# A change to a kernel

A Trainium2 kernel in Tile. Each change is traced through the code before it is run; then its result is given, and at the end why.

## The inputs

From the reference program:

~~~python
D_MODEL = 1024
BATCH = 1
SEQ = 256
DEPTH = 1
MIX_WIDTH = D_MODEL
SGU_GROUPS = 4
SGU_CH = D_MODEL // 8
SGU_WIDTH = SGU_GROUPS * SGU_CH
CHUNK = 128
DIFF_HEADS = 4
DIFF_QK_DIM = D_MODEL // 16
DIFF_V_DIM = 2 * DIFF_QK_DIM
DIFF_QK_WIDTH = DIFF_HEADS * 2 * DIFF_QK_DIM
DIFF_WIDTH = DIFF_HEADS * DIFF_V_DIM
Q_BLOCK = 128
IN_WIDTH = 2 * SGU_WIDTH + 2 * DIFF_QK_WIDTH + DIFF_WIDTH
MEM_LEN = 256
MEM_HEADS = 4
MEM_HEAD_DIM = D_MODEL // MEM_HEADS
MEM_WIDTH = MEM_HEADS * MEM_HEAD_DIM
N_GROUPS = 4
EXPERTS_PER_GROUP = 8
N_EXPERTS = N_GROUPS * EXPERTS_PER_GROUP
TOP_K = 2
D_EXPERT = D_MODEL // 2
EXPERT_BLOCK = 128
RMS_EPS = 1e-6
LN_EPS = 1e-5
N_MIXERS = 2
ATT_HEADS = 8
ATT_HEAD_DIM = D_MODEL // ATT_HEADS
MOBA_BLOCK = 256
MOBA_TOPK = 3
MOBA_QUERY_CHUNK = 32
MLSTM_HEADS = 8
MLSTM_DV = D_MODEL // MLSTM_HEADS
MLSTM_DQK = MLSTM_DV // 2
MLSTM_CHUNK = 64
GATE_SOFTCAP = 15.0
D_FF = 4 * D_MODEL
N_ATTN_LAYERS = (DEPTH + N_MIXERS - 1) // N_MIXERS
def setup_inputs(seed=0):
    out = dict(first_inputs(seed))
    for name, value in second_inputs(seed + 1).items():
        if name != "x":
            out[name + "_2"] = value
    return out
def setup_inputs(seed=0):
    import zlib
    import numpy as np
    out = dict(_drawn_inputs(seed))
    spreads = {}
    factors = {'sgu_ln_b': 3.914,
     'lambda_k1': 4.558,
     'lambda_q2': 4.616,
     'norm_xq': 2.844,
     'norm_mem': 3.618,
     'b_router_group': 50.016,
     'b_router_expert': 30.916,
     'norm_ffn': 3.055}
    for name, (base, spread) in spreads.items():
        noise = np.random.default_rng([zlib.crc32(name.encode()), seed]).standard_normal(out[name].shape)
        drawn = base * np.exp(spread * noise) if base else spread * noise
        out[name] = __import__('jax').numpy.asarray(drawn.astype(out[name].dtype))
    for name, factor in factors.items():
        out[name] = (out[name] * factor).astype(out[name].dtype)
    return out
~~~

## The kernel

This version passes the check below. Parts that the changes do not touch are left out, as marked.

~~~python
from contextlib import ExitStack
import concourse.bass as bass
import concourse.tile as tile
from concourse import mybir
from concourse._compat import with_exitstack
from concourse.bass import ds
F32 = mybir.dt.float32
F32R = mybir.dt.float32r
BF = mybir.dt.bfloat16
I32 = mybir.dt.int32
U32 = mybir.dt.uint32
AF = mybir.ActivationFunctionType
OP = mybir.AluOpType
AX = mybir.AxisListType
NEG = -1.0e30
RMS_EPS = 1e-6
LN_EPS = 1e-5
MAGIC = float(0x5F3759DF)
LAMBDA_INIT = 0.8 - 0.6
CAP = 64
NE = 32
STRIDE = 256
RAW = 6
RAW2 = 2
SPL = 6
POOLQ = (1,)
S0, S1, S2, S3 = 2, 3, 3, 4
UNITS = (0, 1, 4, 5, 6, 7, 2, 3)
class K:
    def __init__(self, tc, I, out):
        self.tc = tc
        self.nc = tc.nc
        self.I = I
        self.out = out
        self.raw2 = None
        self.turn = 0
    def raw_tile(self):
        t = self.turn % (RAW + RAW2)
        self.turn += 1
        pool = self.raw if self.raw2 is None or t < RAW else self.raw2
        return pool.tile([128, 2048], F32, name="raw")
def bcast_rows(ap, n):
    return bass.AP(tensor=ap.tensor, offset=ap.offset, ap=[[0, 128], [1, n]])
C1, C2, C3, C4 = -0.49999818, 0.37500049, -0.31400037, 0.27413783
def rsqrt(k, v, n, scale=None):
    nc = k.nc
    seed = small(k, n, "rqi", dt=I32)
# ... lines 48 to 76 left out
class Chunk:
    def __init__(self, k, src, split=True):
        self.k = k
        a, n = src.shape[1:]
        self.raw, self.his, self.parts = [], [], []
        for h in range(2):
            raw = k.raw_tile()
            k.nc.sync.dma_start(raw.rearrange("p (a n) -> p a n", n=n), src[:, h * a // 2:(h + 1) * a // 2])
            self.raw.append(raw)
        if split:
            self.split()
    def quarter(self, i):
        return self.raw[i // 2][:, (i % 2) * 1024:(i % 2) * 1024 + 1024]
    def high(self):
        hi = self.k.whi.tile([128, 1024], F32R, name="whi")
        self.k.nc.scalar.activation(hi, self.quarter(len(self.his)), AF.Copy)
        self.his.append(hi)
        return len(self.his) == 4
    def low(self, eng=None):
        k, i = self.k, len(self.parts)
        lo = k.wlo.tile([128, 1024], F32R, name="wlo")
        eng = eng or (k.nc.gpsimd if i in POOLQ else k.nc.vector)
        eng.tensor_tensor(lo, self.quarter(i), self.his[i].bitcast(F32), op=OP.subtract)
        self.parts.append((self.his[i], lo))
        return i == 3
    def split(self):
        while not (self.high(), self.low())[1]:
            pass
        return self
    def unit(self, u):
        hi, lo = self.parts[u // 2]
        s = slice((u % 2) * 512, (u % 2) * 512 + 512)
        return hi[:, s], lo[:, s]
def cols(w, c0):
    return w[:, c0:c0 + 512].rearrange("(kt p) n -> p kt n", p=128)
def rows(w, r0):
    return w[r0:r0 + 512, :].rearrange("(ft p) n -> p ft n", p=128)
def tok(tb):
    return slice(tb * 128, tb * 128 + 128)
def half(n):
    return slice(n * 512, n * 512 + 512)
def mm3(nc, out, lhs, rhs, start, stop):
    (lh, ll), (rh, rl) = lhs, rhs
    nc.tensor.matmul(out, lh, rh, start=start, stop=False, skip_group_check=True)
    nc.tensor.matmul(out, lh, rl, start=False, stop=False, skip_group_check=True)
    nc.tensor.matmul(out, ll, rh, start=False, stop=stop, skip_group_check=True)
def token_major(k, xT, chunk, in_turn=False):
    xh, xl = xT
    ps = [k.acc.tile([128, 512], F32, name="acc") for _ in range(2)]
    order = [(kt, tb) for kt in UNITS for tb in range(2)]
    if in_turn:
        order.sort(key=lambda o: o[1])
    for kt, tb in order:
        t = tok(tb)
        mm3(k.nc, ps[tb], (xh[:, kt, t], xl[:, kt, t]), chunk.unit(kt), kt == UNITS[0], kt == UNITS[-1])
    return ps
def feature_major(k, xT, chunk, pool):
    xh, xl = xT
    for pair in range(2):
        ps = pool.tile([128, 2, 256], F32, name="acc" if pool is k.acc else "wk")
        for r in range(2):
            f = tok(2 * pair + r)
            for kt in UNITS:
                wh, wl = chunk.unit(kt)
                mm3(k.nc, ps[:, r], (wh[:, f], wl[:, f]), (xh[:, kt], xl[:, kt]),
                    kt == UNITS[0], kt == UNITS[-1])
        yield pair, ps
def load_gain(k, name):
    gb = k.pa.tile([128, 1024], F32, name="gb", bufs=2)
    src = k.I[name]
    k.nc.gpsimd.dma_start(gb, bcast_rows(src, 1024))
    return gb
def small(k, n, name, bufs=4, dt=F32):
    return k.sm.tile([128, n], dt, name=name if n <= 2 else name + "8", bufs=bufs if n <= 2 else 2)
def mean_sq(k, src, junk=None):
    m = small(k, 1, "ms", 8)
    if junk is None:
        junk = k.wk.tile([128, 512], F32, name="wk")
    k.nc.scalar.activation(junk, src, AF.Square, scale=1.0 / 32, accum_out=m)
    return m
def rms(k, parts):
    v = small(k, 1, "rv")
    if len(parts) == 1:
        k.nc.vector.tensor_scalar(v, parts[0], RMS_EPS, None, op0=OP.add)
    else:
        k.nc.vector.tensor_scalar(v, parts[0], parts[1], RMS_EPS, op0=OP.add, op1=OP.add)
    return rsqrt(k, v, 1)
def diagonal(k, r):
    diag = k.pa.tile([128, 128], F32, name="diag", bufs=2)
    k.nc.vector.tensor_scalar(diag, k.ident, r, None, op0=OP.mult)
    return diag
def split_T(k, y, xT, tb, r=None, halves=(0, 1)):
    nc = k.nc
    xh, xl = xT
    diag = k.ident if r is None else diagonal(k, r)
    for q in halves:
        ps = k.wk.tile([128, 4, 128], F32, name="wk")
        for j in range(4):
            nc.tensor.matmul(ps[:, j], y[:, tok(4 * q + j)], diag, start=True, stop=True)
        d = (slice(None), slice(4 * q, 4 * q + 4), tok(tb))
        nc.scalar.activation(xh[d], ps, AF.Copy)
        nc.vector.tensor_sub(xl[d], ps, xh[d].bitcast(F32))
def new_T(k):
    xh = k.pa.tile([128, 8, 256], F32R, name="hTh", bufs=2)
    xl = k.pa.tile([128, 8, 256], F32R, name="hTl", bufs=2)
    return xh, xl
def project_add(k, xT, w, gb, perm=False):
    nc, x = k.nc, k.x
    y = k.pa.tile([128, 2, 1024], F32, name="big8", bufs=1)
# ... lines 186 to 188 left out
        for tb, ps in enumerate(token_major(k, xT, c, in_turn=(n == 1))):
# ... lines 190 to 199 left out
def setup(k, const):
    nc, I = k.nc, k.I
    x = const.tile([128, 2, 1024], F32, name="x")
    for tb in range(2):
        nc.sync.dma_start(x[:, tb], I["x"][0, tok(tb), :])
    k.x = x
    ident = const.tile([128, 128], F32, name="ident")
    nc.gpsimd.memset(ident, 1.0)
    nc.gpsimd.affine_select(ident, ident, pattern=[[-1, 128]], compare_op=OP.is_equal, fill=0.0,
                            base=0, channel_multiplier=1)
    k.ident = ident
    di = k.pa.tile([128, 384], I32, name="gb", bufs=2)
    nc.gpsimd.iota(di[:, 0:128], pattern=[[1, 128]], base=0, channel_multiplier=-1)
    nc.gpsimd.iota(di[:, 128:384], pattern=[[1, 256]], base=-128, channel_multiplier=-1)
    dn = const.tile([128, 384], F32, name="dn")
    nc.vector.tensor_copy(dn, di)
    for c0 in (0, 256):
# ... lines 217 to 219 left out
def softmax_parts(k, s, n, p):
    nc = k.nc
    nm = small(k, n, "nm")
    nc.vector.tensor_reduce(nm, s, axis=AX.X, op=OP.max, negate=True)
    sm = small(k, n, "sme")
    for i in range(n):
        nc.scalar.activation(p[:, i], s[:, i], AF.Exp, bias=nm[:, i:i + 1],
                             accum_out=sm[:, i:i + 1])
    rs = small(k, n, "rs")
    nc.vector.reciprocal(rs, sm)
    return rs
def first_mixers(k):
    nc, tc, I = k.nc, k.tc, k.I
    x = k.x
    with ExitStack() as ctx:
        pb = ctx.enter_context(tc.tile_pool(name="pb", bufs=1))
        def a4(shape):
            return pb.tile(shape, F32, name="a4", bufs=7)
        def t2(shape):
            return pb.tile(shape, F32, name="t2", bufs=5)
        wi = I["w_in"][0]
        hT = new_T(k)
        y = k.pa.tile([128, 2, 1024], F32, name="big8", bufs=1)
        gmix = k.pa.tile([128, 1024], F32, name="gb", bufs=2)
        nc.sync.dma_start(gmix, bcast_rows(I["norm_mix"], 1024))
        for tb in range(2):
# ... lines 246 to 250 left out
        for tb, ps in enumerate(token_major(k, hT, c)):
# ... lines 252 to 254 left out
        for j, ps in feature_major(k, hT, c, k.acc):
            nc.scalar.activation(qT[:, 2 * j:2 * j + 2], ps, AF.Copy, scale=64 ** -0.5)
        gmem = k.pa.tile([128, 1024], F32, name="gb", bufs=2)
        nc.sync.dma_start(gmem, bcast_rows(I["norm_mem"], 1024))
        mem = k.pa.tile([128, 2, 1024], F32, name="big8", bufs=1)
# ... lines 260 to 263 left out
        subln = pb.tile([128, 1], F32, name="subln")
        nc.sync.dma_start(subln, I["diff_subln"].rearrange("o p -> p o"))
        lng = pb.tile([128, 512], F32, name="lng")
        nc.sync.dma_start(lng, bcast_rows(I["sgu_ln_g"], 512))
        lnb = pb.tile([128, 512], F32, name="lnb")
        nc.sync.dma_start(lnb, bcast_rows(I["sgu_ln_b"], 512))
        bs = pb.tile([128, 512], F32, name="bs")
# ... lines 271 to 275 left out
        for j, ps in feature_major(k, hT, c, k.acc):
# ... lines 277 to 279 left out
        ls = pb.tile([128, 2], F32, name="ls")
        nc.vector.tensor_reduce(ls, lt, axis=AX.X, op=OP.add)
        le = pb.tile([128, 2], F32, name="le")
        nc.scalar.activation(le, ls, AF.Exp)
        lam = pb.tile([128, 1], F32, name="lam")
# ... lines 285 to 288 left out
        for tb in range(2):
# ... lines 290 to 293 left out
        S = {}
        def diff_scores(h):
            s = pb.tile([128, 2, 384], F32, name="t3", bufs=2)
            S[h] = s
            for m in range(2):
                r = slice(m * 64, m * 64 + 64)
                sp = k.wk.tile([128, 384], F32, name="wk")
# ... lines 301 to 313 left out
        def diff_values(h):
            if not po:
                po.extend(k.acc.tile([128, 4, 128], F32, name="acc") for _ in range(2))
            p = S[h][:, 0]
            pt = k.wk.tile([128, 384], F32, name="wk")
# ... lines 319 to 329 left out
        for tb, ps in enumerate(token_major(k, hT, c)):
            nc.scalar.activation(val[:, tb], ps, AF.Copy)
        st = t2([128, 8, 6])
        mv = pb.tile([128, 8, 2], F32, name="mv")
# ... lines 334 to 344 left out
        for tb in range(2):
# ... lines 346 to 350 left out
        for j, ps in feature_major(k, hT, c, k.acc):
# ... lines 352 to 358 left out
        def mem_k(n):
            c = Chunk(k, cols(wkv, n * 512))
            t = a4([128, 4, 256])
            kmT.append(t)
            for j, ps in feature_major(k, mT, c, k.acc):
                nc.scalar.activation(t[:, 2 * j:2 * j + 2], ps, AF.Copy)
                yield
        for j, _ in enumerate(mem_k(0)):
            diff_values(2 + j)
        mh, ml = new_T(k)
        os, oss = [], pb.tile([128, 2, 4], F32, name="oss")
# ... lines 370 to 380 left out
        pw = k.wk.tile([128, 512], F32, name="wk")
# ... lines 382 to 385 left out
        for tb in range(2):
            t = tok(tb)
            sp = k.wk.tile([128, 4, 128], F32, name="wk")
# ... lines 389 to 395 left out
        for _ in mem_k(1):
            pass
        for qb in range(2):
            o = os[qb]
            nc.vector.tensor_mul(o, o, ro[:, qb * 4:qb * 4 + 4, None].to_broadcast([128, 4, 128]))
            pt = k.wk.tile([128, 4, 128], F32, name="wk")
# ... lines 402 to 407 left out
        def mem_v(n):
            c = Chunk(k, cols(wkv, 1024 + n * 512))
            t = a4([128, 2, 512])
            vm.append(t)
            for tb, ps in enumerate(token_major(k, mT, c)):
                nc.scalar.activation(t[:, tb], ps, AF.Copy)
        def mem_q(n, hq):
            c = Chunk(k, cols(I["w_q_mem"][0], n * 512))
            t = a4([128, 4, 256])
            qm.append(t)
            for j, ps in feature_major(k, hq, c, k.acc):
                nc.scalar.activation(t[:, 2 * j:2 * j + 2], ps, AF.Copy, scale=256 ** -0.5)
        y, parts = project_add(k, (mh, ml), I["w_out"][0], gxq)
        hq = new_T(k)
        for tb in range(2):
# ... lines 423 to 425 left out
        PR = {}
        def scores(h):
            for qb in range(2):
                sp = k.wk.tile([128, 1, 256], F32, name="wk")
                for d in range(2):
                    f = 2 * h + d
                    nc.tensor.matmul(sp[:, 0], qm[f // 4][:, f % 4, tok(qb)], kmT[f // 4][:, f % 4],
                                     start=(d == 0), stop=(d == 1))
                p = t2([128, 1, 256])
                rs = softmax_parts(k, sp, 1, p)
                nc.vector.tensor_scalar(p[:, 0], p[:, 0], rs, None, op0=OP.mult)
                PR[h, qb] = p
        oT = []
        def attend(h):
# ... lines 440 to 443 left out
            for qb in range(2):
                pt = k.wk.tile([128, 2, 128], F32, name="wk")
# ... lines 446 to 448 left out
            po = k.wk.tile([128, 2, 256], F32, name="wk")
# ... lines 450 to 467 left out
def route_tables(k, R):
    nc, I = k.nc, k.I
    mp = rp = R.mp
    wr = rp.tile([128, 8, 36], F32, name="wr")
    nc.gpsimd.dma_start(wr[:, :, 0:4], I["w_router_group"][0].rearrange("(kt p) n -> p kt n", p=128))
    nc.gpsimd.dma_start(wr[:, :, 4:36], I["w_router_expert"][0].rearrange("(kt p) n -> p kt n", p=128))
    gc = rp.tile([128, 8], F32, name="gc")
    nc.gpsimd.dma_start(gc, I["norm_ffn"].rearrange("o (kt p) -> p (o kt)", p=128))
    rb = rp.tile([128, 36], F32, name="rb")
    nc.gpsimd.dma_start(rb[:, 0:4], bcast_rows(I["b_router_group"], 4))
    nc.gpsimd.dma_start(rb[:, 4:36], bcast_rows(I["b_router_expert"], 32))
    ii = rp.tile([128, 2, 64], I32, name="ii")
    nc.gpsimd.iota(ii, pattern=[[STRIDE, 2], [1, 64]], base=0, channel_multiplier=0)
    R.iof = iof = mp.tile([128, 128], F32, name="iof")
    nc.vector.tensor_copy(iof, ii.rearrange("p a b -> p (a b)"))
    im = rp.tile([128, 2, 64], I32, name="ii")
    nc.gpsimd.iota(im, pattern=[[0, 2], [1, 64]], base=0, channel_multiplier=0)
    imod = rp.tile([128, 128], F32, name="imod")
    nc.vector.tensor_copy(imod, im.rearrange("p a b -> p (a b)"))
    ri = rp.tile([128, NE], I32, name="ri")
    nc.gpsimd.iota(ri[0:64], pattern=[[STRIDE, NE]], base=0, channel_multiplier=1)
    nc.gpsimd.iota(ri[64:128], pattern=[[STRIDE, NE]], base=0, channel_multiplier=1)
    R.rowid = rowid = mp.tile([128, NE], F32, name="rowid")
    nc.vector.tensor_copy(rowid, ri)
    gi = rp.tile([128, 16], I32, name="gi")
    nc.gpsimd.iota(gi, pattern=[[2 * STRIDE, 16]], base=0, channel_multiplier=0)
    gbase = rp.tile([128, 16], F32, name="gbase")
    nc.vector.tensor_copy(gbase, gi)
    R.fold = fold = mp.tile([128, 64], F32, name="fold")
    nc.vector.tensor_copy(fold[0:64], k.ident[0:64, 0:64])
    nc.vector.tensor_copy(fold[64:128], k.ident[64:128, 64:128])
    tri = rp.tile([128, 128], BF, name="tri")
# ... lines 500 to 502 left out
    ones = rp.tile([128, 128], BF, name="ones")
    nc.gpsimd.memset(ones, 1.0)
    R.tables = imod, gbase, tri, ones, wr, rb, gc
class Router:
    def __init__(self, k, R):
        self.k, self.R = k, R
        rp = R.mp
        self.hT = k.pa.tile([128, 8, 256], F32, name="hTl", bufs=2)
        self.gp = rp.tile([128, 2, 8], F32, name="gp")
        k.nc.vector.memset(self.gp, NEG)
        self.lg = rp.tile([128, 2, NE], F32, name="lg")
        self.g8 = rp.tile([128, 2, 8], F32, name="g8")
        self.gi8 = rp.tile([128, 2, 8], U32, name="gi8")
        self.e8 = rp.tile([128, 2, 8], F32, name="e8")
        self.oh = rp.tile([128, 2, 2, NE], F32, name="oh")
        self.pos = rp.tile([128, 2, 2], F32, name="pos")
        self.lp = [k.wk.tile([128, 36], F32, name="wk") for _ in range(2)]
    def gains(self):
        wr, rb, gc = self.R.tables[4:]
        self.k.nc.vector.tensor_mul(wr, wr, gc[:, :, None].to_broadcast([128, 8, 36]))
    def transposed(self, tb, n, copy):
        nc = self.k.nc
        ps = self.k.wk.tile([128, 4, 128], F32, name="wk")
        for j in range(4):
            nc.tensor.transpose(ps[:, j], self.k.x[:, tb, tok(4 * n + j)], self.k.ident)
        out = self.hT[:, 4 * n:4 * n + 4, tok(tb)]
        if copy is nc.scalar:
            copy.activation(out, ps, AF.Copy)
        else:
            copy.tensor_copy(out, ps)
    def logits(self, tb, n):
        wr = self.R.tables[4]
        for kt in range(4 * n, 4 * n + 4):
            self.k.nc.tensor.matmul(self.lp[tb], self.hT[:, kt, tok(tb)], wr[:, kt],
                                    start=(kt == 0), stop=(kt == 7))
    def groups(self, tb, r):
        nc, lp, rb, gp = self.k.nc, self.lp[tb], self.R.tables[5], self.gp
        nc.vector.scalar_tensor_tensor(gp[:, tb, 0:4], lp[:, 0:4], r, rb[:, 0:4],
                                       op0=OP.mult, op1=OP.add)
        nc.vector.scalar_tensor_tensor(self.lg[:, tb], lp[:, 4:36], r, rb[:, 4:36],
                                       op0=OP.mult, op1=OP.add)
        nc.vector.max(self.g8[:, tb], gp[:, tb])
        nc.vector.max_index(self.gi8[:, tb], self.g8[:, tb], gp[:, tb])
    def experts(self):
        nc, R, rp, oh = self.k.nc, self.R, self.R.mp, self.oh
        g1 = rp.tile([128, 2, 4], F32, name="g1")
        ep = rp.tile([128, 2, 4, 8], F32, name="ep")
        el = rp.tile([128, 2, 8], F32, name="el")
        ei = rp.tile([128, 2, 8], U32, name="ei")
        self.eid = eid = rp.tile([128, 2, 2], F32, name="eid")
# ... lines 553 to 559 left out
        for tb in range(2):
# ... lines 561 to 568 left out
        self.M = M = rp.tile([128, 2, NE], BF, name="M")
        nc.vector.tensor_add(M, oh[:, :, 0], oh[:, :, 1])
    def counts(self):
        nc, M = self.k.nc, self.M
        tri, ones = self.R.tables[2:4]
        self.pp = pp = self.k.wk.tile([128, 2, NE], F32, name="wk")
        nc.tensor.matmul(pp[:, 0], tri, M[:, 0], start=True, stop=True)
        nc.tensor.matmul(pp[:, 1], ones, M[:, 0], start=True, stop=False)
        nc.tensor.matmul(pp[:, 1], tri, M[:, 1], start=False, stop=True)
    def slots(self):
        nc, R = self.k.nc, self.R
        op = R.mp.tile([128, 4, NE], F32, name="op")
        R.sid = R.mp.tile([128, 2, 2], F32, name="sid")
        for i in range(4):
            tb, kk = divmod(i, 2)
            nc.vector.scalar_tensor_tensor(op[:, i], self.oh[:, tb, kk], 1.0, self.pp[:, tb], op0=OP.mult,
                                           op1=OP.mult, accum_out=self.pos[:, tb, kk:kk + 1])
        nc.vector.scalar_tensor_tensor(R.sid, self.eid, float(STRIDE), self.pos, op0=OP.mult, op1=OP.add)
    def slots_by_group(self):
        nc, R, gbase = self.k.nc, self.R, self.R.tables[1]
        for tb in range(2):
            nc.vector.tensor_tensor(R.sidm[:, tb], R.sid[:, tb, :, None].to_broadcast([128, 2, 16]),
                                    gbase[:, None, :].to_broadcast([128, 2, 16]), op=OP.subtract)
    def exps(self):
        nc, rp, gp, e8 = self.k.nc, self.R.mp, self.gp, self.e8
        gn = rp.tile([128, 2], F32, name="gn")
        nc.vector.tensor_scalar(gn, self.g8[:, :, 0], -1.0, None, op0=OP.mult)
        d = rp.tile([128, 2], F32, name="d")
        nc.vector.tensor_sub(d, e8[:, :, 1], e8[:, :, 0])
        ge = rp.tile([128, 2, 4], F32, name="ge")
        self.gs = gs = rp.tile([128, 2], F32, name="gs")
        for tb in range(2):
            nc.scalar.activation(ge[:, tb], gp[:, tb, 0:4], AF.Exp, bias=gn[:, tb:tb + 1],
                                 accum_out=gs[:, tb:tb + 1])
        self.ed = rp.tile([128, 2], F32, name="ed")
        nc.scalar.activation(self.ed, d, AF.Exp)
    def weights(self):
        nc, R, rp = self.k.nc, self.R, self.R.mp
        imod = R.tables[0]
        den = rp.tile([128, 2], F32, name="den")
        nc.vector.scalar_tensor_tensor(den, self.ed, 1.0, self.gs, op0=OP.add, op1=OP.mult)
        self.w = w = rp.tile([128, 2, 2], F32, name="w")
        nc.vector.reciprocal(w[:, :, 0], den)
        nc.vector.tensor_mul(w[:, :, 1], w[:, :, 0], self.ed)
        self.po = rp.tile([128, 4, 128], F32, name="usb", bufs=2)
# ... lines 614 to 616 left out
        self.wf = rp.tile([128, 4, NE], F32, name="wf")
        nc.vector.tensor_mul(self.wf, self.oh.rearrange("p t k e -> p (t k) e"),
                             w.rearrange("p t k -> p (t k)")[:, :, None].to_broadcast([128, 4, NE]))
    def row_weights(self):
        k, nc, R = self.k, self.k.nc, self.R
        pw = k.wk.tile([128, NE], F32, name="wk")
        for i in range(4):
            nc.tensor.matmul(pw, self.po[:, i], self.wf[:, i], start=(i == 0), stop=(i == 3))
        nc.vector.tensor_copy(R.wc, pw)
    def rows(self):
        k, nc, R = self.k, self.k.nc, self.R
        ps = k.wk.tile([128, 2, 256], F32, name="wk")
        for kk in range(2):
            for tb in range(2):
                nc.tensor.transpose(ps[:, kk, tok(tb)], R.sid[:, tb, kk:kk + 1].to_broadcast([128, 128]),
                                    k.ident)
        nc.vector.tensor_copy(R.P, ps)
    def overflow(self):
        k, nc, R, rp, oh = self.k, self.k.nc, self.R, self.R.mp, self.oh
        ov = rp.tile([128, 2, 2], F32, name="ov")
        nc.vector.tensor_scalar(ov, self.pos, float(CAP), None, op0=OP.is_ge)
        wo = rp.tile([128, 2, 2], F32, name="wo")
        nc.vector.tensor_mul(wo, self.w, ov)
        for tb in range(2):
            nc.vector.tensor_scalar(R.wov[:, tb], oh[:, tb, 0], wo[:, tb, 0:1], None, op0=OP.mult)
            nc.vector.scalar_tensor_tensor(R.wov[:, tb], oh[:, tb, 1], wo[:, tb, 1:2], R.wov[:, tb],
                                           op0=OP.mult, op1=OP.add)
        self.ovs = rp.tile([128, 1], F32, name="ovs")
        nc.vector.tensor_reduce(self.ovs, ov, axis=AX.XY, op=OP.add)
    def flag(self):
        k, nc, R = self.k, self.k.nc, self.R
        pf = k.wk.tile([1, 128], F32, name="wk")
        nc.tensor.transpose(pf, self.ovs, k.ident)
        ff = R.mp.tile([1, 1], F32, name="ff")
        nc.vector.tensor_reduce(ff, pf, axis=AX.X, op=OP.add)
        nc.vector.tensor_copy(R.flag, ff)
class Routing:
    pass
def moe(k, oT):
    nc, tc, I = k.nc, k.tc, k.I
    x = k.x
    wg, wu, wd = I["w_gate"][0], I["w_up"][0], I["w_down"][0]
    R = Routing()
    with ExitStack() as ctx:
        R.mp = mp = ctx.enter_context(tc.tile_pool(name="moe", bufs=1))
        R.rp = mp
        R.P = mp.tile([128, 2, 256], F32, name="P")
        R.sidm = mp.tile([128, 2, 2, 16], F32, name="sidm")
        R.wc = mp.tile([128, NE], F32, name="wc")
        R.wov = mp.tile([128, 2, NE], F32, name="wov")
        R.flag = mp.tile([1, 1], I32, name="flag")
        k.raw2 = R.raw2 = ctx.enter_context(tc.tile_pool(name="raw2", bufs=RAW2))
        k.turn = 0
        route_tables(k, R)
        gain = load_gain(k, "norm_ffn")
# ... lines 672 to 674 left out
        for tb, ps in enumerate(token_major(k, oT, c)):
            xs = x[:, tb, 0:512]
            nc.vector.tensor_add(xs, xs, ps)
            parts[tb].append(mean_sq(k, xs, mp.tile([128, 512], F32, name="usb", bufs=2)))
        last = Chunk(k, cols(w_o, 512))
        def load(e, kind):
            if kind < 2:
                src = (wg, wu)[kind][e].rearrange("(p kt) n -> p kt n", p=128)
            else:
                src = wd[e].rearrange("(p ft) n -> p ft n", p=128)
            return Chunk(k, src, split=False)
# ... lines 686 to 689 left out
        def load_ahead():
            while order and len(loaded) < (RAW + RAW2) // 2:
                c = order.pop(0)
                chunks[c] = load(*c)
                loaded.append(chunks[c])
        def his(n):
            for _ in range(n):
                load_ahead()
                if loaded:
                    lows.append(loaded[0])
                    if loaded[0].high():
                        loaded.pop(0)
        def los(n, eng=None):
            for c in lows[:n]:
                c.low(eng)
            del lows[:n]
        def split(n):
            for _ in range(n):
                his(1)
                los(1)
        XG = {}
        def one_hots(g):
            D = mp.tile([128, 2, 128], F32, name="D", bufs=2)
            for tb in range(2):
                s0, s1 = (R.sidm[:, tb, i, g:g + 1] if g else R.sid[:, tb, i:i + 1] for i in range(2))
                d0 = mp.tile([128, 128], F32, name="d0", bufs=2)
# ... lines 716 to 718 left out
                else:
                    d1 = mp.tile([128, 128], F32, name="d1", bufs=1)
# ... lines 721 to 723 left out
            xg = k.pa.tile([128, 2, 8, 2, 64], F32R, name="hTh", bufs=2)
            XG[g] = xg, D
        def gather(g, q):
            xg, D = XG[g]
            ps = k.wk.tile([128, 4, 128], F32, name="wk")
            for j in range(4):
                for tb in range(2):
                    nc.tensor.matmul(ps[:, j], R.h[:, tb, tok(4 * q + j)], D[:, tb],
                                     start=(tb == 0), stop=(tb == 1))
            src = ps.rearrange("p kt (e s) -> p e kt s", e=2)
            hi, lo = (xg[:, :, 4 * q:4 * q + 4, i] for i in range(2))
            nc.scalar.activation(hi, src, AF.Copy)
            nc.vector.tensor_sub(lo, src, hi.bitcast(F32))
        def gu(e, chunk, units=UNITS):
            ps = k.wk.tile([128, 512], F32, name="wk")
            xg = XG[e // 2][0]
            for kt in units:
                st = xg[:, e % 2, kt].rearrange("p h s -> p (h s)")
                for i, w in enumerate(chunk.unit(kt)):
                    nc.tensor.matmul(ps, st, w, start=(kt == units[0] and i == 0),
                                     stop=(kt == units[-1] and i == 1))
            return ps
        def scatter(e, dt, yh, yl):
            for tb in range(2):
                for n in range(2):
                    for i, y in enumerate((yh, yl)):
                        nc.tensor.matmul(macc[tb][n], dt[:, tok(tb)], y[:, half(n)], start=False,
                                         stop=(e == NE - 1 and i == 1), skip_group_check=True)
        gsb = {}
        def gate(e, n=0):
            ps = gu(e, chunks.pop((e, 0)), UNITS if e else range(8))
            split(n)
            g = mp.tile([128, 512], F32, name="gsb", bufs=2)
            nc.scalar.activation(g, ps, AF.Copy)
            gsb[e] = g
        q = Router(k, R)
        y = R.h = k.pa.tile([128, 2, 1024], F32, name="big8", bufs=1)
        acc = [k.acc.tile([128, 512], F32, name="acc") for _ in range(2)]
        def project(tb, units):
            xh, xl = oT
            for kt in units:
                mm3(nc, acc[tb], (xh[:, kt, tok(tb)], xl[:, kt, tok(tb)]), last.unit(kt),
                    kt == UNITS[0], kt == UNITS[-1])
        def add(tb):
            xs = x[:, tb, 512:1024]
            nc.vector.tensor_add(xs, xs, acc[tb])
            parts[tb].append(mean_sq(k, xs, mp.tile([128, 512], F32, name="usb", bufs=2)))
        def gained(tb, n):
            out = y[:, tb].rearrange("t (kt p) -> t p kt", kt=8)[:, n * 64:n * 64 + 64]
            xs, gs = (v[:, half(n)].rearrange("t (p kt) -> t p kt", kt=8) for v in (x[:, tb], gain))
            nc.gpsimd.tensor_tensor(out, xs, gs, op=OP.mult)
        def init(tb):
            for n in range(2):
                macc[tb].append(k.acc.tile([128, 512], F32, name="acc"))
                nc.tensor.matmul(macc[tb][n], k.ident, x[:, tb, half(n)], start=True, stop=False,
                                 skip_group_check=True)
        order_of = {nc.tensor.engine, nc.scalar.engine, nc.vector.engine, nc.gpsimd.engine}
        macc = [[], []]
# ... lines 782 to 831 left out
        pend = None
        with tc.manual_schedule(engines=order_of):
            for e in range(NE):
                ps = gu(e, chunks.pop((e, 1)))
                u = mp.tile([128, 512], F32, name="usb", bufs=2)
# ... lines 837 to 849 left out
                pt = k.wk.tile([128, 2, 4, 64], F32, name="wk")
                for i, t in enumerate((gsb[e], u)):
                    for f in range(4):
                        nc.tensor.matmul(pt[:, i, f], t[:, f:512:4], R.fold, start=True, stop=True)
                if e == NE - 1:
                    scatter(*pend)
                sg = mp.tile([128, 4, 64], F32, name="sg", bufs=2)
                nc.scalar.activation(sg, pt[:, 0], AF.Silu)
                a = mp.tile([128, 4, 64], F32, name="a", bufs=2)
                nc.vector.tensor_mul(a, sg, pt[:, 1])
                ahl = mp.tile([128, 4, 2, 64], F32R, name="ahl", bufs=2)
# ... lines 861 to 863 left out
                if g < NE // 2:
                    gather(g, e % 2)
                split(S2)
                if e + 1 < NE:
                    gate(e + 1)
                if e == 0:
                    q.row_weights()
                if e == 1:
                    q.flag()
                split(S3 - (e == NE - 2))
                c = chunks.pop((e, 2))
                py = [k.wk.tile([128, 512], F32, name="wk") for _ in range(2)]
                for u in UNITS:
                    f, n = divmod(u, 2)
                    st = ahl[:, f].rearrange("p a b -> p (a b)")
                    for i, w in enumerate(c.unit(u)):
                        nc.tensor.matmul(py[n], st, w, start=(u < 2 and i == 0),
                                         stop=(u in UNITS[-2:] and i == 1), skip_group_check=True)
                t0 = mp.tile([128, 2, 256], F32, name="t0", bufs=1)
                nc.gpsimd.tensor_scalar(t0, R.P, R.rowid[:, e:e + 1], None, op0=OP.is_equal)
                dt = mp.tile([128, 256], F32R, name="dt", bufs=2)
# ... lines 885 to 887 left out
                y8 = k.pa.tile([128, 2, 1024], F32R, name="hTl", bufs=2)
                yh, yl = y8[:, 0], y8[:, 1]
                for n in range(2):
                    s = half(n)
                    nc.scalar.activation(yh[:, s], py[n], AF.Copy, scale=R.wc[:, e:e + 1])
                    nc.vector.scalar_tensor_tensor(yl[:, s], py[n], R.wc[:, e:e + 1], yh[:, s].bitcast(F32),
                                                   op0=OP.mult, op1=OP.subtract)
                pend = (e, dt, yh, yl)
                if e == 3:
                    gf = load_gain(k, "norm_final")
                    g1 = load_gain(k, "norm_mix_pre_2")
                if e == 6:
                    nc.gpsimd.tensor_tensor(g1, g1, gf, op=OP.mult)
        scatter(*pend)
        k.raw2 = None
        wq = I["attn_w_qkv_2"][0]
        ahead = [Chunk(k, cols(wq, c0), split=(c0 == 0)) for c0 in (0, 1024, 2048)]
        spill(k, R, macc)
    return macc, gf, g1, ahead
def spill(k, R, macc):
    nc, tc, I = k.nc, k.tc, k.I
    n_over = nc.values_load(R.flag[0:1, 0:1], min_val=0, max_val=512)
    with tc.If(n_over > 0):
        hT = k.pa.tile([128, 8, 256], F32, name="hTl", bufs=2)
        for kt in range(8):
            ps = k.wk.tile([128, 256], F32, name="wk")
            for tb in range(2):
                nc.tensor.transpose(ps[:, tok(tb)], R.h[:, tb, tok(kt)], k.ident)
            nc.scalar.activation(hT[:, kt], ps, AF.Copy)
        with tc.For_i(0, NE, 1) as e:
            def half_load(name, j):
                w = R.raw2.tile([128, 2048], F32, name="raw")
                src = I[name][0][ds(e, 1)].rearrange("o (p a) n -> p (o a) n", p=128)
                a, n = src.shape[1:]
                nc.sync.dma_start(w.rearrange("p (a n) -> p a n", n=n), src[:, j * a // 2:(j + 1) * a // 2])
                return w
            pg = [[k.wk.tile([128, 512], F32, name="wk") for _ in range(2)] for _ in range(2)]
            for i, name in enumerate(("w_gate", "w_up")):
                for j in range(2):
                    w = half_load(name, j)
                    for kt in range(4):
                        for tb in range(2):
                            nc.tensor.matmul(pg[tb][i], hT[:, 4 * j + kt, tok(tb)], w[:, half(kt)],
                                             start=(j == 0 and kt == 0), stop=(j == 1 and kt == 3))
            aT = []
            for tb in range(2):
                a = R.mp.tile([128, 512], F32, name="gsb", bufs=2)
                nc.scalar.activation(a, pg[tb][0], AF.Silu)
                nc.vector.tensor_mul(a, a, pg[tb][1])
                pt = k.wk.tile([128, 4, 128], F32, name="wk")
                for f in range(4):
                    nc.tensor.transpose(pt[:, f], a[:, f:512:4], k.ident)
                t = R.mp.tile([128, 4, 128], F32, name="usb", bufs=2)
                nc.scalar.activation(t, pt, AF.Copy)
                aT.append(t)
            py = [[k.wk.tile([128, 512], F32, name="wk") for _ in range(2)] for _ in range(2)]
            for j in range(2):
                w = half_load("w_down", j)
                for f in range(2):
                    for tb in range(2):
                        for n in range(2):
                            nc.tensor.matmul(py[tb][n], aT[tb][:, 2 * j + f], w[:, half(2 * f + n)],
                                             start=(j == 0 and f == 0), stop=(j == 1 and f == 1))
            for tb in range(2):
                for n in range(2):
                    ys = R.mp.tile([128, 512], F32, name="gsb", bufs=2)
                    nc.vector.tensor_scalar(ys, py[tb][n], R.wov[:, tb, ds(e, 1)], None, op0=OP.mult)
                    nc.tensor.matmul(macc[tb][n], k.ident, ys, start=False, stop=True,
                                     skip_group_check=True)
def add_normed(k, acc, ug, gb, tb, s2):
    nc, x = k.nc, k.x
    s4 = small(k, 1, "s4")
    nc.vector.tensor_mul(s4, s2, s2)
    v = None
    for n in range(2):
        m = mean_sq(k, acc[n])
        nc.vector.tensor_mul(ug[:, half(n)], acc[n], gb[:, half(n)])
        v0, v = v, small(k, 1, "rv")
        nc.vector.tensor_scalar(v, m, s4, RMS_EPS if n == 0 else v0, op0=OP.mult, op1=OP.add)
    r = rsqrt(k, v, 1, s2)
    for n in range(2):
        s = half(n)
        nc.vector.scalar_tensor_tensor(x[:, tb, s], ug[:, s], r, x[:, tb, s], op0=OP.mult, op1=OP.add)
        yield n
def second(k, macc, gf, gG, ahead):
    nc, tc, I = k.nc, k.tc, k.I
    x = k.x
    with ExitStack() as ctx:
        p3 = ctx.enter_context(tc.tile_pool(name="p3", bufs=1))
        def a4(shape, dt=F32):
            return p3.tile(shape, dt, name="a4", bufs=6)
        ones = p3.tile([128, 128], F32, name="ones")
        nc.gpsimd.memset(ones, 1.0)
        hT = new_T(k)
        y = k.pa.tile([128, 2, 1024], F32, name="big8", bufs=1)
        vs = p3.tile([128, 4], F32, name="vs")
        for tb in range(2):
            z = a4([128, 1024])
            for n in range(2):
                nc.vector.tensor_mul(z[:, half(n)], macc[tb][n], gG[:, half(n)])
                split_T(k, z, hT, tb, halves=(n,))
        for tb in range(2):
            px, py = [], []
            for n in range(2):
                xs, ys = x[:, tb, half(n)], y[:, tb, half(n)]
                px.append(mean_sq(k, macc[tb][n], xs))
                nc.vector.tensor_mul(ys, macc[tb][n], gf[:, half(n)])
                py.append(mean_sq(k, ys, xs))
            v1, v2 = vs[:, tb:tb + 1], vs[:, 2 + tb:3 + tb]
# ... lines 997 to 999 left out
            nc.vector.tensor_scalar(v2, v1, RMS_EPS, my, op0=OP.mult, op1=OP.add)
        r4 = rsqrt(k, vs, 4)
        rb = p3.tile([128, 256], F32, name="rb")
        pr = k.wk.tile([128, 256], F32, name="wk")
        for tb in range(2):
            nc.tensor.matmul(pr[:, tok(tb)], ones, diagonal(k, r4[:, 2 + tb:3 + tb]), start=True, stop=True)
        nc.vector.tensor_copy(rb, pr)
        for tb in range(2):
            nc.vector.tensor_scalar(x[:, tb], y[:, tb], r4[:, tb:tb + 1], None, op0=OP.mult)
        gm = load_gain(k, "norm_mix_post_2")
        g2 = load_gain(k, "norm_ffn_pre_2")
        wq = I["attn_w_qkv_2"][0]
        oh, ol = new_T(k)
        def by_token(out, ps, scale):
            nc.vector.scalar_tensor_tensor(out, ps, scale, rb[:, None, :].to_broadcast([128, 2, 256]),
                                           op0=OP.mult, op1=OP.mult)
        for hf in range(2):
            c = ahead[0] if hf == 0 else Chunk(k, cols(wq, 512))
            qT = a4([128, 4, 256])
            for j, ps in feature_major(k, hT, c, k.acc):
                by_token(qT[:, 2 * j:2 * j + 2], ps, 128 ** -0.5)
            c = ahead[1].split() if hf == 0 else Chunk(k, cols(wq, 1536))
            kT = a4([128, 4, 256])
            for j, ps in feature_major(k, hT, c, k.acc):
                by_token(kT[:, 2 * j:2 * j + 2], ps, 1.0)
            c = ahead[2].split() if hf == 0 else Chunk(k, cols(wq, 2560))
            v = a4([128, 2, 512])
            for tb, ps in enumerate(token_major(k, hT, c)):
                nc.scalar.activation(v[:, tb], ps, AF.Copy, scale=r4[:, 2 + tb:3 + tb])
            for hh in range(4):
                h = 4 * hf + hh
                sp = k.wk.tile([128, 384], F32, name="wk")
                nc.tensor.matmul(sp[:, 0:128], qT[:, hh, 0:128], kT[:, hh, 0:128], start=True, stop=True)
                nc.tensor.matmul(sp[:, 128:384], qT[:, hh, 128:256], kT[:, hh], start=True, stop=True)
                s = p3.tile([128, 384], F32, name="sc", bufs=2)
                nc.vector.scalar_tensor_tensor(s, k.dn, 2.0 ** -(h + 1.0), sp, op0=OP.mult, op1=OP.add)
                pt = k.wk.tile([128, 384], F32, name="wk")
                for qb, c0, c1 in ((0, 0, 128), (1, 128, 384)):
                    p = s[:, None, c0:c1]
                    rs = softmax_parts(k, p, 1, p)
                    nc.vector.tensor_scalar(p[:, 0], p[:, 0], rs, None, op0=OP.mult)
                    for kb in range(qb + 1):
                        nc.tensor.transpose(pt[:, c0 + kb * 128:c0 + kb * 128 + 128],
                                            p[:, 0, tok(kb)], k.ident)
                pT = p3.tile([128, 384], F32, name="pT", bufs=2)
                nc.scalar.activation(pT, pt, AF.Copy)
                po = k.wk.tile([128, 256], F32, name="wk")
                f = tok(hh)
                nc.tensor.matmul(po, v[:, 0, f], pT[:, 0:256], start=True, stop=False, skip_group_check=True)
                nc.tensor.matmul(po[:, 128:256], v[:, 1, f], pT[:, 256:384], start=False, stop=True,
                                 skip_group_check=True)
                nc.scalar.activation(oh[:, h], po, AF.Copy)
                nc.vector.tensor_sub(ol[:, h], po, oh[:, h].bitcast(F32))
        xg = [a4([128, 1024]) for _ in range(2)]
        gmg = p3.tile([128, 1024], F32, name="gmg")
        for tb in range(2):
            nc.gpsimd.tensor_tensor(xg[tb], x[:, tb], g2, op=OP.mult)
        nc.gpsimd.tensor_tensor(gmg, gm, g2, op=OP.mult)
        acc = [[], []]
        ug = k.pa.tile([128, 2, 1024], F32, name="big8", bufs=1)
        z = [a4([128, 1024]) for _ in range(2)]
        parts = [[], []]
        for n in range(2):
            c = Chunk(k, cols(I["attn_w_o_2"][0], n * 512))
            for tb, ps in enumerate(token_major(k, (oh, ol), c, in_turn=(n == 1))):
                parts[tb].append(mean_sq(k, ps))
                nc.vector.tensor_mul(z[tb][:, half(n)], ps, gmg[:, half(n)])
                acc[tb].append(ps)
        hT = new_T(k)
        s2 = []
        for tb in range(2):
            r = rms(k, parts[tb])
            for n in range(2):
                s = half(n)
                nc.vector.scalar_tensor_tensor(z[tb][:, s], z[tb][:, s], r, xg[tb][:, s],
                                               op0=OP.mult, op1=OP.add)
                split_T(k, z[tb], hT, tb, halves=(n,))
            px = []
            for n in range(2):
                s = half(n)
                nc.vector.tensor_mul(ug[:, tb, s], acc[tb][n], gm[:, s])
                nc.vector.scalar_tensor_tensor(x[:, tb, s], ug[:, tb, s], r, x[:, tb, s],
# ... lines 1082 to 1084 left out
            t = p3.tile([128, 1], F32, name="s2", bufs=2)
# ... lines 1086 to 1089 left out
        acc = [[k.acc.tile([128, 512], F32, name="acc") for _ in range(2)] for _ in range(2)]
        def up(j):
            c = Chunk(k, cols(wu, j * 512))
            ah = a4([128, 4, 256], F32R)
            al = a4([128, 4, 256], F32R)
            for pair, ps in feature_major(k, hT, c, k.wk):
                rl = p3.tile([128, 2, 256], F32, name="rl", bufs=2)
                nc.scalar.activation(rl, ps, AF.Relu)
                q = slice(2 * pair, 2 * pair + 2)
                nc.scalar.activation(ah[:, q], rl, AF.Square)
                nc.vector.tensor_mul(rl, rl, rl)
                nc.vector.tensor_sub(al[:, q], rl, ah[:, q].bitcast(F32))
            return ah, al
        def down(j, a):
            ah, al = a
            c = Chunk(k, rows(wd, j * 512))
            order = [(tb, u // 2, u % 2) for u in UNITS for tb in range(2)]
            if j == 7:
                order.sort(key=lambda o: o[0])
            for tb, f, n in order:
                t = tok(tb)
                mm3(nc, acc[tb][n], (ah[:, f, t], al[:, f, t]), c.unit(2 * f + n),
                    j == 0 and f == 0, j == 7 and f == UNITS[-1] // 2)
# ... lines 1113 to 1117 left out
        ug = k.pa.tile([128, 2, 1024], F32, name="big8", bufs=1)
        for tb in range(2):
# ... lines 1120 to 1122 left out
def model(ctx: ExitStack, tc: tile.TileContext, I, out):
    k = K(tc, I, out)
    const = ctx.enter_context(tc.tile_pool(name="const", bufs=1))
    k.sm = ctx.enter_context(tc.tile_pool(name="small", bufs=1))
    k.raw = ctx.enter_context(tc.tile_pool(name="rawp", bufs=RAW))
    k.whi = ctx.enter_context(tc.tile_pool(name="whip", bufs=SPL))
    k.wlo = ctx.enter_context(tc.tile_pool(name="wlop", bufs=SPL))
    k.pa = ctx.enter_context(tc.tile_pool(name="pa", bufs=1))
    k.acc = ctx.enter_context(tc.tile_pool(name="accp", bufs=4, space=bass.MemoryType.PSUM))
    k.wk = ctx.enter_context(tc.tile_pool(name="wkp", bufs=4, space=bass.MemoryType.PSUM))
# ... lines 1133 to 1135 left out
_INS = ['x', 'mem', 'norm_mix', 'w_in', 'sgu_ln_g', 'sgu_ln_b', 'sgu_w', 'sgu_b', 'lambda_q1',
# ... lines 1137 to 1141 left out
def kernel(**inputs):
# ... lines 1143 to 1149 left out
    for name in _INS:
        a = _np.ascontiguousarray(inputs[name])
        arrays[f"in_{name}"] = a
        aps[name] = nc.dram_tensor(f"in_{name}", a.shape, _mybir.dt.from_np(a.dtype),
                                   kind="ExternalInput").ap()
    out = nc.dram_tensor("out_0", (1, 256, 1024), F32, kind="ExternalOutput").ap()
# ... lines 1156 to 1160 left out
~~~

## The check

Each version is built for the chip and then run in the instruction-level simulator with its race detector on. The run must end, and the outputs must be finite and agree with the reference within bounds. A version can fail by a data race, a semaphore race, a deadlock, NaN or inf, wrong values, a read of memory that it has not written, or a refusal by the build. The simulator fills memory that was never written with NaN and refuses most reads of bytes that still belong to an earlier tile. Tile gives a tile its slot at its first write; tiles of one tag take their slots in the order in which the code first writes them, while other ready work may be reordered; a deadlock over slots is found when the kernel is built.

## Change 1, to the kernel above

~~~diff
--- before.py
+++ after.py
@@ -120,9 +120,10 @@
     nc.tensor.matmul(out, lh, rh, start=start, stop=False, skip_group_check=True)
     nc.tensor.matmul(out, lh, rl, start=False, stop=False, skip_group_check=True)
     nc.tensor.matmul(out, ll, rh, start=False, stop=stop, skip_group_check=True)
-def token_major(k, xT, chunk, in_turn=False):
+def token_major(k, xT, chunk, in_turn=False, pool=None):
     xh, xl = xT
-    ps = [k.acc.tile([128, 512], F32, name="acc") for _ in range(2)]
+    pool = pool or k.acc
+    ps = [pool.tile([128, 512], F32, name="acc" if pool is k.acc else "wk") for _ in range(2)]
     order = [(kt, tb) for kt in UNITS for tb in range(2)]
     if in_turn:
         order.sort(key=lambda o: o[1])
@@ -898,13 +899,36 @@
                     g1 = load_gain(k, "norm_mix_pre_2")
                 if e == 6:
                     nc.gpsimd.tensor_tensor(g1, g1, gf, op=OP.mult)
-        scatter(*pend)
-        k.raw2 = None
-        wq = I["attn_w_qkv_2"][0]
-        ahead = [Chunk(k, cols(wq, c0), split=(c0 == 0)) for c0 in (0, 1024, 2048)]
-        spill(k, R, macc)
-    return macc, gf, g1, ahead
-def spill(k, R, macc):
+            k.raw2 = None
+            wq = I["attn_w_qkv_2"][0]
+            ahead = [Chunk(k, cols(wq, c0), split=False) for c0 in (2048, 0, 1024)]
+            hT = new_T(k)
+            head = R, macc, g1, hT
+            scatter(*pend)
+            gained_T(k, *head)
+        ahead[0].split()
+        spill(k, R, macc, head)
+    return macc, gf, hT, ahead
+def gained_T(k, R, macc, gain, hT):
+    nc = k.nc
+    xh, xl = hT
+    todo = None
+    def low(d, ps):
+        nc.vector.tensor_sub(xl[d], ps, xh[d].bitcast(F32))
+    for tb in range(2):
+        for n in range(2):
+            z = R.mp.tile([128, 512], F32, name=("usb", "gsb")[n], bufs=2)
+            nc.vector.tensor_mul(z, macc[tb][n], gain[:, half(n)])
+            if todo:
+                low(*todo)
+            ps = k.wk.tile([128, 4, 128], F32, name="wk")
+            for j in range(4):
+                nc.tensor.transpose(ps[:, j], z[:, tok(j)], k.ident)
+            d = (slice(None), slice(4 * n, 4 * n + 4), tok(tb))
+            nc.scalar.activation(xh[d], ps, AF.Copy)
+            todo = d, ps
+    low(*todo)
+def spill(k, R, macc, head):
     nc, tc, I = k.nc, k.tc, k.I
     n_over = nc.values_load(R.flag[0:1, 0:1], min_val=0, max_val=512)
     with tc.If(n_over > 0):
@@ -954,6 +978,7 @@
                     nc.vector.tensor_scalar(ys, py[tb][n], R.wov[:, tb, ds(e, 1)], None, op0=OP.mult)
                     nc.tensor.matmul(macc[tb][n], k.ident, ys, start=False, stop=True,
                                      skip_group_check=True)
+        gained_T(k, *head)
 def add_normed(k, acc, ug, gb, tb, s2):
     nc, x = k.nc, k.x
     s4 = small(k, 1, "s4")
@@ -969,7 +994,7 @@
         s = half(n)
         nc.vector.scalar_tensor_tensor(x[:, tb, s], ug[:, s], r, x[:, tb, s], op0=OP.mult, op1=OP.add)
         yield n
-def second(k, macc, gf, gG, ahead):
+def second(k, macc, gf, hT, ahead):
     nc, tc, I = k.nc, k.tc, k.I
     x = k.x
     with ExitStack() as ctx:
@@ -978,14 +1003,8 @@
             return p3.tile(shape, dt, name="a4", bufs=6)
         ones = p3.tile([128, 128], F32, name="ones")
         nc.gpsimd.memset(ones, 1.0)
-        hT = new_T(k)
         y = k.pa.tile([128, 2, 1024], F32, name="big8", bufs=1)
         vs = p3.tile([128, 4], F32, name="vs")
-        for tb in range(2):
-            z = a4([128, 1024])
-            for n in range(2):
-                nc.vector.tensor_mul(z[:, half(n)], macc[tb][n], gG[:, half(n)])
-                split_T(k, z, hT, tb, halves=(n,))
         for tb in range(2):
             px, py = [], []
             for n in range(2):
@@ -1013,19 +1032,24 @@
         def by_token(out, ps, scale):
             nc.vector.scalar_tensor_tensor(out, ps, scale, rb[:, None, :].to_broadcast([128, 2, 256]),
                                            op0=OP.mult, op1=OP.mult)
+        def values(c, **how):
+            v = a4([128, 2, 512])
+            for tb, ps in enumerate(token_major(k, hT, c, **how)):
+                nc.scalar.activation(v[:, tb], ps, AF.Copy, scale=r4[:, 2 + tb:3 + tb])
+            return v
         for hf in range(2):
-            c = ahead[0] if hf == 0 else Chunk(k, cols(wq, 512))
+            if hf == 0:
+                v = values(ahead[0], in_turn=True, pool=k.wk)
+            c = ahead[1].split() if hf == 0 else Chunk(k, cols(wq, 512))
             qT = a4([128, 4, 256])
             for j, ps in feature_major(k, hT, c, k.acc):
                 by_token(qT[:, 2 * j:2 * j + 2], ps, 128 ** -0.5)
-            c = ahead[1].split() if hf == 0 else Chunk(k, cols(wq, 1536))
+            c = ahead[2].split() if hf == 0 else Chunk(k, cols(wq, 1536))
             kT = a4([128, 4, 256])
             for j, ps in feature_major(k, hT, c, k.acc):
                 by_token(kT[:, 2 * j:2 * j + 2], ps, 1.0)
-            c = ahead[2].split() if hf == 0 else Chunk(k, cols(wq, 2560))
-            v = a4([128, 2, 512])
-            for tb, ps in enumerate(token_major(k, hT, c)):
-                nc.scalar.activation(v[:, tb], ps, AF.Copy, scale=r4[:, 2 + tb:3 + tb])
+            if hf == 1:
+                v = values(Chunk(k, cols(wq, 2560)))
             for hh in range(4):
                 h = 4 * hf + hh
                 sp = k.wk.tile([128, 384], F32, name="wk")
~~~

### Trace

1. The diff, hunk by hunk.
 - `token_major` gains `pool`. Its two [128,512] F32 tiles, one 2 KiB bank each, take tag `acc` or `wk`.
 - The end of `moe`: `k.raw2 = None`, three unsplit chunks in column order (2048, 0, 1024), `new_T` (tags `hTh`, `hTl`), the last `scatter` and `gained_T` move inside `manual_schedule`. `ahead[0].split()` and `spill` follow it. The return carries `hT` in place of `g1`.
 - `gained_T` is new: `z` in tags `usb`/`gsb`, `ps` in `wk`, output in `hT`.
 - `spill` calls `gained_T` after its loop, inside the `If`.
 - `second` loses its `new_T` and its z/`split_T` loop; V for hf 0 comes first, from `wk` tiles.

2. Column order. `ahead` holds 2048, 0, 1024, which are V, Q, K. The new code uses `values(ahead[0])`, then `ahead[1]` for `qT` and `ahead[2]` for `kT`. For hf 1 the offsets are 512, 1536 and 2560. Each half gets the columns it had before.

3. Raw slots. `raw_tile` picks `self.raw` when `raw2 is None`. Three chunks take 3×2 = 6 tiles against RAW = 6. Their former occupants are freed by the highs and lows of the last expert's chunks. At e = 31 `c.unit(u)` has already indexed all four `parts`, so those lows stand earlier in the code. `spill` loads through `R.raw2`, a separate pool. No shortage arises.

4. Do the moved tiles find slots? For `hTl`, e = 30 and e = 31 hold the two slots through `y8`. `if e == NE - 1: scatter(*pend)` reads e = 30's tile in the middle of trip 31, so `hT.xl` can take that slot. `y8` of e = 31 is read by the final scatter, which comes before every transpose on TensorE. For `hTh`, the last gathers serve experts 30 and 31. `gu(e, ...)` at e = 30 is group 14's last possible `(e, 1)` use or earlier, since expert 31 maps to group 15. `hT.xh` goes over group 14's tile. Then `oh` takes group 15's slot, and `ol` takes the slot left by `y8` 31 or by `spill`'s own `hTl` tile.

5. `spill` with the branch taken: its `hTl` tile needs one slot while `hT.xl` is live. The two slots are `hT.xl` and the finished `y8` 31, so it fits exactly. The `gained_T` inside the branch rewrites the same `hT` and asks for no third slot.

6. `gained_T` under fixed engine order.
 - Trip (0,0): VectorE multiplies `macc[0][0]` into a `usb` z; TensorE writes four transposes; ScalarE writes `xh[d]`.
 - Trip (0,1): VectorE multiplies into a `gsb` z, then does low(0,0), which needs only ScalarE's earlier write. TensorE and ScalarE then handle the second tile.
 - Trip (1,0): z takes the other `usb` slot; u of e = 31 was consumed by the `R.fold` matmuls.
 - Trip (1,1): z takes the other `gsb` slot; the final `low(*todo)` closes it.
 At most two `ps` tiles await their low, against four `wk` slots whose last users, e = 31's `ps`, `pt` and the two `py`, are emptied by instructions earlier on ScalarE and VectorE. No engine waits on something behind its own position.

7. Can two engines meet in one bank here? ScalarE reads `ps` for `xh[d]`, and VectorE reads the same bank in `low`. The subtract also takes `xh[d].bitcast(F32)`, so it waits for the activation. VectorE's multiply reads `macc[tb][n]` only after that bank's last scatter matmul. The Trainium skill on PSUM names collisions per bank and quadrant; each shared pair here has a data dependency.

8. Values of `hT`. `split_T` used `y[:, tok(4 * q + j)]` of a 1024-wide z. Now z is 512 wide and `z[:, tok(j)]` selects the same features, with the same destination `d`. `transpose` on F32 z with an F32 identity matches other printed uses. `low` has one PSUM input and one SBUF input, legal on VectorE. The gain was `gG`, the second gain returned by `moe`, which is `g1` after `g1*gf` at e = 6. Same product.

9. Does reading `macc` before `spill` spoil the accumulation? The skill's PSUM page says that VectorE does not change the written bits, and a matmul without `first_mm` adds where the bit is set. All four `acc` slots are held by `macc`, so no start=True matmul touches those banks in between. When the branch runs, the `For_i` adds the overflow and `gained_T` recomputes `hT` from the new sums. The call is indented beside `with tc.For_i`, hence after the loop. If overflow is zero, the first result stands. Both paths are right.

10. Lifetimes around pool closing. `R.mp` and `R.raw2` are entered in the `ExitStack`, and `spill` is still inside it. `hT` lives in `k.pa`, which survives into `second`. The gain `g1` is read until `spill` ends; `gm` and `g2` then need both `gb` slots, and `gf`'s reads precede them in the code.

11. `second`: is V first a slot knot? `whi` has 6 slots. `ahead[0]` holds 4; `ahead[1].split()` takes 2 and waits for V's matmuls, which come earlier. These need `hT` and two `wk` tiles, following `pr`. `pr` needs `r4` and is copied to `rb`. The evacuating activation needs only `r4`. None needs `ahead[1]`, so the chain ends. The Q tiles in `acc` wait for `macc`, whose last reads are in the px/py loop above.

12. Tag `a4`: v, qT, kT, qT, kT, v make six tiles; the two z tiles are gone. `xg` then reuses hf 0's slots, done after its four heads. Space does not grow.

13. Names. `values` closes over `hT`, `r4`, `a4`; `hT` is rebound only after the hf loop, so every call sees `moe`'s tile. `gained_T` now fills all 8×256 columns of both parts: kt 0–3 and 4–7, for tb 0 and 1. The call in `model` is left out; the return still has four items in parameter order.

14. Weighing. No fault was found. The riskiest new access is the early read of `macc` and the later rewrite of `hT` in the branch; `gained_T(k, *head)` after the loop closes it. The residue is how the builder treats the larger manually scheduled block. The forecast is a pass.

Verdict before the run: it passes the check (chance of passing: 88 in 100).

### Result

The version passed the check.

## Why change 1 passed

A near version deadlocked:

~~~text
DeadlockException: Deadlock detected!
Tile raw_7941 (needed by I-7925, BassTileLoopBlock from kernel.py::941) is waiting for a slot of tag 'raw' (without tag= or offset=, a tile's tag is its name) of pool 'raw2' (bufs=2); only 1 of that tag's slots is held (by raw_7817), but this control-flow block can't start until as many are free as its body uses.
If the tiles on a line above must be live at the same time, raise bufs= for their tag or give some of them another tag.
  line 1180, in kernel: with _tile.TileContext(nc) as tc:
~~~

From that version to this one:

~~~diff
--- before.py
+++ after.py
@@ -903,7 +903,6 @@
             wq = I["attn_w_qkv_2"][0]
             ahead = [Chunk(k, cols(wq, c0), split=False) for c0 in (2048, 0, 1024)]
-            z = R.raw2.tile([128, 2, 1024], F32, name="raw")
             hT = new_T(k)
-            head = macc, g1, z, hT
+            head = R, macc, g1, hT
             scatter(*pend)
             gained_T(k, *head)
@@ -911,5 +910,5 @@
         spill(k, R, macc, head)
     return macc, gf, hT, ahead
-def gained_T(k, macc, gain, z, hT):
+def gained_T(k, R, macc, gain, hT):
     nc = k.nc
     xh, xl = hT
@@ -919,10 +918,11 @@
     for tb in range(2):
         for n in range(2):
-            nc.vector.tensor_mul(z[:, tb, half(n)], macc[tb][n], gain[:, half(n)])
+            z = R.mp.tile([128, 512], F32, name=("usb", "gsb")[n], bufs=2)
+            nc.vector.tensor_mul(z, macc[tb][n], gain[:, half(n)])
             if todo:
                 low(*todo)
             ps = k.wk.tile([128, 4, 128], F32, name="wk")
             for j in range(4):
-                nc.tensor.transpose(ps[:, j], z[:, tb, tok(4 * n + j)], k.ident)
+                nc.tensor.transpose(ps[:, j], z[:, tok(j)], k.ident)
             d = (slice(None), slice(4 * n, 4 * n + 4), tok(tb))
             nc.scalar.activation(xh[d], ps, AF.Copy)
~~~

The weak place is scratch that stays live across the `tc.For_i` in `spill`, because `gained_T(k, *head)` is called again after that loop. In the near version `z = R.raw2.tile(..., name="raw")` was made once and carried in `head`, so the second call still needed it. Pool `raw2` has RAW2 = 2 slots, and the loop body loads its weights through `R.raw2.tile([128, 2048], F32, name="raw")`. The message gives the deciding rule: the block cannot start until as many slots are free as its body uses. It names only one held slot, by raw_7817, likely that `z`. The loop waits for `z`, and `z` is released only after the loop.

The passing version writes `z = R.mp.tile([128, 512], F32, name=("usb", "gsb")[n], bufs=2)` afresh in each call. The first call's four tiles are last read by its transposes, before the branch. The second call's tiles are first written after the loop. Nothing in `raw2`, `usb` or `gsb` made by `gained_T` therefore spans the loop, though its body uses all three tags. What does span it fits: `hT`'s low half holds one `hTl` slot beside the branch's own `hTl` tile, and the body asks for neither `hTl` nor `hTh`. `macc` keeps the four `acc` banks, while the body takes its PSUM tiles from `wk`.

On a chip. No chip run of this version is shown, and a pass in the simulator leaves that open.

The trace in hindsight. No single step decided it. Step 6 places the four `z` tiles in `usb` and `gsb` for the first call, and step 5 counts `hTl` across the branch. No step counts the loop's two `raw` slots, or asks whether `z` stays live over the loop for the second call; step 3 says only "a separate pool".

Step 4 is false in "`gu(e, ...)` at e = 30 is group 14's last possible `(e, 1)` use or earlier". `XG[e // 2]` gives group 15 for both 30 and 31; group 14 serves 28 and 29, so its slot frees after e = 29's use. The slot conclusion stands.

Step 3 leans partly on left-out lines for the last loads. The pass settles step 14's doubt about the larger scheduled block.

To carry over. When scratch is used both before a `For_i` and after it, check whether one tile is kept live across the loop, and subtract it from the tag's `bufs` before comparing with what the loop body needs.
